# A change to a kernel

A Trainium2 kernel in raw Bass. Each change is traced through the code before it is run; then its result is given, and at the end why.

## The inputs

From the reference program:

~~~python
D_MODEL = 1024
BATCH = 1
SEQ = 512
DEPTH = 2
MIX_WIDTH = D_MODEL
A_WIDTH = MIX_WIDTH // 2
B_WIDTH = MIX_WIDTH - A_WIDTH
A_HEADS = 4
A_V_HEAD = A_WIDTH // A_HEADS
A_QK_HEAD = A_V_HEAD // 2
B_HEAD = 64
B_Q_HEADS = B_WIDTH // B_HEAD
B_KV_HEADS = 2
B_REP = B_Q_HEADS // B_KV_HEADS
GRID_W = 64
ROPE_THETA = 10000.0
NUM_BUCKETS = 32
MAX_DISTANCE = 128
Q_BLOCK = 128
EPS = 1e-6
SPLIT_SIZES = [A_WIDTH, A_WIDTH, A_WIDTH, A_WIDTH,
               B_WIDTH, B_KV_HEADS * B_HEAD, B_KV_HEADS * B_HEAD, B_WIDTH]
IN_COLS = sum(SPLIT_SIZES)
SPLIT_POINTS = [int(v) for v in np.cumsum(SPLIT_SIZES)[:-1]]
N_META = 16
BLOCK = 128
A_HEADS_2 = 8
A_HEAD_DIM = 64
IDX_HEADS = 8
IDX_DIM = 64
TOPK_MAX = 256
N_BUCKETS = 32
B_HEADS = 4
B_QK_DIM = 128
B_V_DIM = 256
ROPE_BASE = 10000.0
C_HEADS = 16
C_HEAD_DIM = 64
D_FF = 2816
CONV_WIDTH = 3
A_Q = A_HEADS_2 * A_HEAD_DIM
A_IQ = IDX_HEADS * IDX_DIM
B_QK = B_HEADS * B_QK_DIM
B_V = B_HEADS * B_V_DIM
EVEN_OUT = A_Q + B_V
def setup_inputs(seed=0):
    out = dict(first_inputs(seed))
    for name, value in second_inputs(seed + 1).items():
        if name != "x":
            out[name + "_2"] = value
    return out
def setup_inputs(seed=0):
    import zlib
    import numpy as np
    out = dict(_drawn_inputs(seed))
    spreads = {}
    factors = {'q_norm_g': 7.156,
     'k_norm_g': 6.982,
     'even_gn_gain_2': 3.692,
     'ffn_conv_b_2': 8.0,
     'rel_bias_2': 3.351}
    for name, (base, spread) in spreads.items():
        noise = np.random.default_rng([zlib.crc32(name.encode()), seed]).standard_normal(out[name].shape)
        drawn = base * np.exp(spread * noise) if base else spread * noise
        out[name] = __import__('jax').numpy.asarray(drawn.astype(out[name].dtype))
    for name, factor in factors.items():
        out[name] = (out[name] * factor).astype(out[name].dtype)
    return out
~~~

## The kernel

This version passes the check below. Parts that the changes do not touch are left out, as marked.

~~~python
import math
from contextlib import ExitStack
import numpy as np
import concourse.bass as bass
from concourse import mybir
F32 = mybir.dt.float32
F32R = mybir.dt.float32r
ACT = mybir.ActivationFunctionType
ALU = mybir.AluOpType
AX = mybir.AxisListType
P = 128
D = 1024
KD = D // P
SEQ = 512
NB1 = SEQ // P
META = 16
TOK = META + SEQ
NB2 = -(-TOK // P)
PAD = NB2 * P
FRONT = 272
EPS = 1e-6
DEPTH = 2
A_HEADS, A_DV, A_DQK = 4, 128, 64
# ... lines 24 to 32 left out
R_HEADS, R_DK, R_DV = 4, 128, 256
# ... lines 34 to 49 left out
        self.sem, self.base = sem, COUNT_START
    def at(self, n):
        return self.base + n
# ... lines 53 to 80 left out
    before = (n[:, None] < n[None, :]).astype(f)
# ... lines 82 to 89 left out
def open_core(nc, ctx, dram):
# ... lines 91 to 96 left out
    def sb(name, shape, dt=F32, side=None, into=ctx):
        tile = into.enter_context(nc.sbuf_tensor(own(name), shape, dt, side=side))
        if -(-4 * math.prod(shape[1:]) // ROW_UNIT) % 2:
            into.enter_context(nc.sbuf_tensor(own("row_pad"), [P, ROW_UNIT // 4], F32, side=side))
        return tile
    def ps(name, shape, into=ctx):
        return into.enter_context(nc.psum_tensor(own(name), shape, F32))
    def count(name):
        counter = Count(ctx.enter_context(nc.semaphore(name)))
        c.counters.append(counter)
        return counter
    c.sb, c.ps, c.count = sb, ps, count
# ... lines 109 to 111 left out
    c.eye, c.may_see, c.rank_mask, c.logit_mask, c.before, c.from_key_on, c.flip = (
        c.square[:, i, :] for i in range(7))
# ... lines 114 to 144 left out
    c.mixed = count("mixed")
# ... lines 146 to 173 left out
    c.first_summed = count("first_summed")
# ... lines 175 to 192 left out
    c.inner_hi = count("inner_hi")
    c.qk_taken = count("qk_taken")
# ... lines 195 to 200 stand in the diff
    c.z_exp = count("z_exp")
    c.z_log = count("z_log")
    c.plus_made = count("plus_made")
    c.plus_hi = count("plus_hi")
    c.plus_lo_dve = count("plus_lo_dve")
    c.plus_lo_pool = count("plus_lo_pool")
    c.rest_ready = count("rest_ready")
    c.stick_made = count("stick_made")
    c.y_hi = count("y_hi")
    c.y_lo = count("y_lo")
# ... lines 211 to 227 left out
        count(name) for name in ("index_keys", "index_added", "rank_step", "bias_first", "bias_next", "bias_rest"))
# ... lines 229 to 232 left out
        count(name) for name in ("tables_landed", "lines_stored", "lines_repeated", "bias_landed"))
# ... lines 234 to 257 left out
        product, seg, i, _ = self.list[g]
# ... lines 259 to 265 left out
        c, product = self.c, self.list[g][0]
# ... lines 267 to 274 left out
        c, product = self.c, self.list[g][0]
# ... lines 276 to 280 left out
        c, product = self.c, self.list[g][0]
# ... lines 282 to 287 left out
        c, product = self.c, self.list[g][0]
# ... lines 289 to 294 left out
def stream(c, pe, bank, times, blocks=4):
# ... lines 296 to 298 left out
    def __init__(self, eng, counter, start=0):
        self.eng, self.counter, self.n = eng, counter, start
# ... lines 301 to 322 left out
def wide_tile(pe, out, weight, w_hi, w_lo, act_hi, act_lo, chunks, split, before_chunk=None, between=None):
    banks = out if isinstance(out, tuple) else joining_banks(out, split)
# ... lines 325 to 334 left out
def row_tile(pe, out, at, u, v, w_hi, w_lo, act_hi, act_lo, chunks, before_chunk=None, between=None):
# ... lines 336 to 351 left out
def product_stage(c, product, acts, split, ring, ahead, solo=False):
# ... lines 353 to 437 left out
def led_product_stage(c, product, src, tokens, gain, split, update=None, side=None, opened=False, total=None, summed=False, held=None,
# ... lines 439 to 448 left out
    SUMS, COLUMNS = 6, 7
# ... lines 450 to 463 left out
    with ExitStack() as stage:
# ... lines 465 to 469 left out
        norm = Rstd(c, stage, lambda k: src[:, k, :], tokens, squares=side.room_for_squares() if side is not None else None, total=total, whole=True,
                    spread=wide if spread is None else spread, side=None if held is None else "right", summed=summed, held=held,
                    tree=update.mix if update is not None else None)
        parts = Parts(c, stage if held is None else held, src, tokens, gain, room=whole, side=None if held is None else "right")
        last_split = first + n_panels - (1 if held is None else 0)
        banks = c.ps("product_banks", [P, 8 if update is None else COLUMNS, 512], stage)
# ... lines 476 to 505 left out
        with nc.Block() as block:
# ... lines 507 to 593 left out
            def _(pe):
# ... lines 595 to 613 left out
                def open_by_chunk():
# ... lines 615 to 618 left out
                    head, behind = ([at for at in opening if (at < in_first) == early] for early in (True, False))
# ... lines 620 to 687 left out
        self.c, self.x, self.mix = c, x, mix
# ... lines 689 to 705 left out
    mix = update.mix
# ... lines 707 to 712 left out
        norm = Rstd(c, stage, lambda k: halves(psum[k % RING], SEQ), SEQ, columns=False, spread=update.spread, last_on_pe=True, shape=two)
# ... lines 714 to 928 left out
def output_stage(c, last):
    nc = c.nc
    out = c.dram["out"]
    RING, UNITS = 6, 2 * NB1
    with ExitStack() as stage:
        rows = [c.sb(f"out_rows{n}", [P, 512], into=stage) for n in range(UNITS)]
        root, rstd = (c.sb(f"out_{what}", [P, NB1], into=stage) for what in ("root", "rstd"))
# ... lines 936 to 985 left out
    at = lambda t, n: t[:, SEQ * n:SEQ * (n + 1)]
# ... lines 987 to 1011 left out
def diff_stage(c, cell, y, sliding, neg_lam, lines, late, parts, norm, spare, heads_turn):
# ... lines 1013 to 1019 left out
    T_COUNT, PASSES = 2, 3 * KD
    N_AT, N_END = 2, 2 + 2 * NB1
    late_0 = panels.tiles_before(columns_late)
    first_half, last_half = range(0, PASSES // 2), range(PASSES // 2, PASSES)
    w_hi, w_lo = panel_view(c.hi[a_side], late), panel_view(c.lo[a_side], late)
    with ExitStack() as stage:
        at = lambda t, n: t[:, wide * n:wide * (n + 1)]
        q_hi, q_lo, k_hi, k_lo = ([at(t, n) for t in (c.hi[b_side], c.lo[b_side])] for n in range(4))
        x = [c.sb(f"logits{j}", [P, wide], into=stage) for j in range(4)]
        weights = spare
# ... lines 1030 to 1035 left out
        mixed = c.ps("mixed", [P, 512], stage)
# ... lines 1037 to 1136 left out
                def mix(n):
                    h, b = units[n]
                    if n == 0:
                        pe.wait_ge(c.dve_took.sem, c.dve_took.at(2))
                    if (h, b) == (2, 0):
                        pe.wait_ge(c.act_took.sem, c.act_took.at(NB1))
                    pe.wait_ge(c.turned_out.sem, c.turned_out.at(n + 1))
                    pe.wait_ge(c.mix_out.sem, c.mix_out.at(n))
                    for t in range(NB1):
                        done = pe.matmul(mixed[:, 0:A_DV], e_turned[n % 2][:, t, :], cell.rows[:, t, AV + A_DV * h:AV + A_DV * (h + 1)],
                                         start=(t == 0), stop=(t == NB1 - 1))
                    done.then_inc(c.mixed.sem, 1)
# ... lines 1149 to 1249 left out
    for counter, n in ((c.staged_hi, 2 * A), (c.staged_lo, 2 * A), (c.scores_ready, 2 * U), (c.logits_made, 2 * U), (c.exp_made, 2 * U),
                       (c.weights_made, U), (c.turned, U), (c.turned_out, U), (c.mixed, U), (c.mix_out, U), (c.dve_step, 2 * U),
                       (c.rows_cleared, 4), (c.dve_took, T_COUNT), (c.act_took, NB1)):
# ... lines 1253 to 1256 left out
    return [("N", t, 0, 256) for t in range(tiles)]
# ... lines 1258 to 1279 left out
    into = Product(c, KD, 256, [Segment(1, columns(weight_in, 0, 256), T_tiles(), spread_into(qk_tile, SEQ)),
                                Segment(3, columns(weight_in, 2048, 256), N_tiles(NB1), scaled_rows_into(rows, start=BQ)),
                                Segment(2, columns(weight_in, 256, 256), T_tiles(), spread_into(lambda p, j: qk_tile(p + 1, j), SEQ)),
                                Segment(2, columns(weight_in, 2816, 256), T_tiles(), spread_into(gate_tile, SEQ)),
                                Segment(1, columns(weight_in, 1024, 256), N_tiles(NB1), scaled_rows_into(rows, start=AV)),
                                Segment(2, columns(weight_in, 1536, 256), N_tiles(NB1), scaled_rows_into(rows, start=AG, func=ACT.Silu))])
# ... lines 1286 to 1308 left out
        self.sums, self.root, self.rstd = (c.sb(f"rope_{what}", [P, NB1, self.HEADS], into=stage) for what in ("sums", "root", "rstd"))
        self.vectors = c.sb("lambda_vectors", [P, 4, A_DQK], into=stage)
        self.product = c.sb("lambda_product", [P, A_DQK], into=stage)
# ... lines 1312 to 1392 left out
        for counter, n in ((c.load_done, 64), (c.rope_squared, NB1), (c.rope_summed, NB1), (c.rope_root, 1), (c.rope_normed, NB1),
                           (c.rope_part, 2 * NB1), (c.rope_made, NB1), (c.dots_made, 2), (c.powers_made, 1), (c.dve_step, 2 + 2 * NB1)):
            counter.base += n
def heads_stage(c, layer, lam_init, cell, y, y_parts, out, out_product, turn):
    nc = c.nc
    H, PAIRS, HALVES = B_HEADS, B_HEADS // 2, (slice(0, B_D), slice(B_D, P))
# ... lines 1399 to 1411 left out
        sums, log, rstd = (c.sb(f"subln_{what}", [P, NB1, A_HEADS], into=stage) for what in ("sums", "log", "rstd"))
        scores = [c.ps(f"heads_scores{j}", [P, SEQ], stage) for j in range(2)]
        logits = [c.ps(f"heads_logits{j}", [P, SEQ], stage) for j in range(2)]
        mixed = [c.ps(f"heads_mixed{j}", [P, SEQ], stage) for j in range(2)]
        banks = ["pair0", "keys", "max0", "max1", "pair1", "max2", "pair2", "max3", "max4", "pair3", "max5", "first0", "max6", "first1",
                 "max7", "first2", "first3"]
        def bank_of(use):
            return turn[banks.index(use) % 2]
# ... lines 1420 to 1470 left out
                def mix(h, t):
                    if t == 0:
                        pe.wait_ge(c.head_out.sem, c.head_out.at(h - 1))
                    pe.wait_ge(c.keys_exp.sem, c.keys_exp.at(NB1 * h + t + 1))
                    first = B_D if h % 2 == 0 else 0
                    done = pe.matmul(mixed[h % 2][:], values[:, t, h // PER_GROUP, first:first + P], e[:, NB1 * (h % 2) + t, :],
                                     start=(t == 0), stop=(t == NB1 - 1))
                    if t == NB1 - 1:
                        done.then_inc(c.head_mixed.sem, 1)
# ... lines 1480 to 1684 left out
    for counter, n in ((c.load_done, 16), (c.head_turned, 1 + PAIRS), (c.head_hi, H), (c.head_lo, H), (c.keys_hi, 2 * B_KV), (c.keys_lo, 2 * B_KV),
                       (c.query_copied, H), (c.head_scored, NB1 * H), (c.max_found, NB1 * H), (c.max_turned, H),
                       (c.max_row, H), (c.keys_scored, NB1 * H), (c.keys_exp, NB1 * H), (c.head_mixed, H), (c.head_inverse, H),
                       (c.act_step, H), (c.gate_scaled, H), (c.head_out, H), (c.y_hi, PAIRS),
                       (c.y_lo, PAIRS - 1), (c.first_squared, NB1), (c.first_summed, NB1), (c.first_log, 2), (c.first_rstd, 1),
                       (c.first_gate, NB1), (c.first_made, A_HEADS), (c.first_turned, A_HEADS), (c.first_hi, A_HEADS), (c.first_lo, A_HEADS)):
# ... lines 1691 to 1726 left out
def selected_stage(c, cell, mask, sliding, columns_bias, values, spare):
    nc = c.nc
    H, HALVES, MAX_ROW = A2_HEADS, (slice(0, 64), slice(64, P)), (64, 0)
# ... lines 1730 to 1753 left out
        def rows_of(h):
            return HALVES[h % 2]
# ... lines 1756 to 1820 left out
                def mix(h, t):
                    if h == 0 and t == 0:
                        pe.wait_ge(c.values_placed.sem, c.values_placed.at(1))
                    if t == 0:
                        pe.wait_ge(c.head_out.sem, c.head_out.at(h - 1))
                    pe.wait_ge(c.keys_exp.sem, c.keys_exp.at(2 * h + 1 + min(t, 1)))
                    k, u, at = seen(t) - t * P, max(t * P, META), 64 * (h % 2)
                    pe.matmul(mixed[h % 2][:, u - META:], values[0:k, t, h // 2, at:at + P],
                              e[h % 2][0:k, Stick.stored(t, u):Stick.stored(t, u) + TOK - u], start=(t == 0), stop=(t == NB2 - 1),
                              skip_group_check=True)
# ... lines 1831 to 2089 left out
def joined_product_stage(c, product, first, rest, parts, split, ahead):
    nc, panels = c.nc, c.panels
    FIRST, REST, RING = 4, 8, 2
# ... lines 2093 to 2173 left out
class IndexSide(Side):
# ... lines 2175 to 2177 left out
    HALVES = (slice(0, 64), slice(64, P))
# ... lines 2179 to 2274 left out
    def add_unit(self, dve, n):
# ... lines 2276 to 2278 left out
        if h == 0:
            u, weight = b * P, self.cell.iw[:, b, 0:1]
# ... lines 2281 to 2321 left out
    def pool(self, pool):
        c = self.c
        last = [c.zeroed, 2]
# ... lines 2325 to 2332 left out
        def query_low(h):
            rows, slot = self.HALVES[h % 2], self.query[h % 4]
# ... lines 2335 to 2387 left out
def retention_stage(c, rows, y, next_panel):
# ... lines 2389 to 2392 left out
    scale = (1.0, float(np.float32(R_DK ** -0.5)))
    with ExitStack() as stage:
        used = 1 - next_panel % 2
        slot = [t[:, PAD * n:PAD * (n + 1)] for t in (c.hi[used], c.lo[used]) for n in range(3)]
# ... lines 2397 to 2403 left out
        root, rstd, shift = ([c.sb(f"group_{name}{j}", [P, NB2], into=stage) for j in range(2)] for name in ("root", "rstd", "shift"))
        turn = c.ps("ret_turn", [P, 1024], stage)
        scores = [c.ps(f"ret_scores{j}", [P, 1024], stage) for j in range(2)]
        mixed = [c.ps(f"ret_mixed{j}", [P, 512], stage) for j in range(2)]
        def result(h, b):
            return rows[:, b, R_DV * h:R_DV * (h + 1)]
# ... lines 2410 to 2413 left out
        with nc.Block() as block:
# ... lines 2415 to 2419 left out
            def _(pe):
# ... lines 2421 to 2442 left out
                def mix(h, b):
                    n = NB2 * h + b
                    pe.wait_ge(c.logits_made.sem, c.logits_made.at(NB2 * h + b + 1))
                    pe.wait_ge(c.mix_out.sem, c.mix_out.at(n - 1))
                    for t in range(b + 1):
                        at = offset[t] + (b - t) * P
                        done = pe.matmul(mixed[n % 2][:, 0:R_DV], decayed[h % 2][:, at:at + P],
                                         rows[:, t, RV + R_DV * h:RV + R_DV * (h + 1)], start=(t == 0), stop=(t == b))
                    done.then_inc(c.mixed.sem, 1)
# ... lines 2452 to 2635 left out
class Stick:
# ... lines 2637 to 2639 left out
    BANK = 432
    WIDE = 512 + 2 * BANK
    FIRST = 912
# ... lines 2643 to 2651 left out
    def banks(psum, part):
        return psum[:, 0, 0:512] if part == 0 else psum[:, 1:3, 0:Stick.BANK]
    @staticmethod
    def of(tile, part):
        return tile[:, 0:512] if part == 0 else tile[:, 512:Stick.WIDE].rearrange("p (b n) -> p b n", b=2)
# ... lines 2657 to 2663 left out
def odd_tiles(first):
    tiles, taken = [], {"H": 0, "N": 0}
    for group in range(S_HEADS // 4):
        for third, m in ODD_ORDER:
            kind = "N" if third == 2 else "H"
# ... lines 2669 to 2673 left out
def odd_stage(c, into, q, taken, ahead):
    nc, panels = c.nc, c.panels
    first = into.first
    tile_0 = panels.tiles_before(first)
    starts = block_starts(TOK)
# ... lines 2679 to 2692 stand in the diff
        return [tiles[n] for n in PLAN.get((h, slot), ())]
    def panel_behind(h):
        group, m = divmod(h + 2, GROUP)
        if m == 3 or not (0, 1) <= (group, m) <= (H // GROUP - 1, 1):
            return None
        return first + 3 * group + 2 + m
    def panel_free(panel):
        return max(tile.n for tile in tiles if tile.panel == panel - 2) + 1
    with ExitStack() as stage:
        parts, norm = ahead.parts, ahead.norm
# ... lines 2703 to 2713 stand in the diff
        keys_all = c.sb("stick_keys_all", [P, P], F32R, into=stage)
        keys_under = c.sb("stick_keys_under", [P, P], F32R, into=stage)
        never = c.sb("stick_never", [P, P], F32R, into=stage)
        never_last = c.sb("stick_never_last", [P, META], F32R, into=stage)
        allowed = c.sb("stick_allowed", [P, META], into=stage)
        z = [c.ps(f"stick_z{j}", [P, 3, 512], stage) for j in range(2)]
# ... lines 2720 to 2726 stand in the diff
                return lead_banks[tile.n % len(lead_banks)]
            return mixed if tile.n < PER_GROUP and tile.n % 2 == 0 else product
        HALVES = (slice(0, 64), slice(64, P))
# ... lines 2730 to 2736 stand in the diff
            return q[n][rows, 2 * tile.group + tile.j, :]
        def wait_tile(eng, tile):
# ... lines 2739 to 2746 stand in the diff
                for g in range(first, first + 3 * H // GROUP):
                    panels.load(sp, g + 2)
            @block.scalar
            def _(act):
# ... lines 2751 to 2758 stand in the diff
                            done = act.activation(queries_of(tile, n, rows), taken_of(tile)[rows, :], ACT.Copy)
                        done.then_inc(c.qk_hi.sem, 1)
                def take_all(h, slot):
                    for tile in tiles_in(h, slot):
                        take(tile)
# ... lines 2764 to 2766 left out
                def key_high(h):
                    if h >= H:
                        return
                    (keys,) = (tile for tile in tiles if (tile.kind, tile.group, tile.j, tile.half) == ("K", h // GROUP, (h // 2) % 2, 1))
                    act.wait_ge(c.qk_taken.sem, c.qk_taken.at(keys.taken_before + 1))
                    act.wait_ge(c.z_ready.sem, c.z_ready.at(2 * (h - 1)))
                    for rows in (HALVES[h % 2], HALVES[1 - h % 2]):
# ... lines 2774 to 2781 stand in the diff
                panels.hi(act, first + 1)
                norm.act_inverse(act, sums, sums[:, 1528:1536])
                act.preload_act_table_set("natural_log_exp_and_others")
                act.activation(eye[:], c.eye, ACT.Copy).then_inc(c.stick_constants.sem, 1)
                act.activation(keys_on[:], c.from_key_on, ACT.Copy, scale=-8.0).then_inc(c.stick_constants.sem, 1)
                act.activation(keys_all[:], c.ones[:], ACT.Copy, scale=-8.0).then_inc(c.stick_constants.sem, 1)
                act.wait_ge(c.rstd_ready.sem, c.rstd_ready.at(1))
                for n in range(LEAD):
                    take(tiles[n])
                    if n == 3:
                        key_high(0)
# ... lines 2793 to 2826 stand in the diff
                                dve.wait_ge(c.qk_lo.sem, c.qk_lo.at(2 * (2 * tile.group + tile.j)))
                            elif tile.kind == "K" and tile.group > 1:
                                dve.wait_ge(c.k_low.sem, c.k_low.at(GROUP * (tile.group - 2) + 2 * tile.j + 2))
                        at = token_half(tile.half)
                        dve.tensor_tensor(taken_of(tile)[:, at], bank_of(tile)[:, 0:at.stop - at.start], norm.spread[:, at],
                                          ALU.mult).then_inc(c.qk_taken.sem, 1)
                def take_all(h, slot):
# ... lines 2834 to 2843 stand in the diff
                chain = Chain(dve, c.dve_step)
                chain.step(dve.tensor_scalar(allowed[:], c.before[:, P - META:P], c.before[:, P - META:P - META + 1], None,
                                             ALU.subtract))
                dve.tensor_scalar(never_last[:], allowed[:], 1.0, -NEVER, ALU.subtract, ALU.mult).then_inc(c.stick_constants.sem, 1)
                dve.tensor_scalar(keys_under[:], c.from_key_on, 1.0, 8.0, ALU.subtract, ALU.mult).then_inc(c.stick_constants.sem, 1)
                panels.lo(dve, first + 1)
                dve.wait_ge(c.rstd_ready.sem, c.rstd_ready.at(1))
                for n in range(LEAD):
# ... lines 2852 to 2864 stand in the diff
                        dve.wait_ge(c.plus_lo_pool.sem, c.plus_lo_pool.at(new))
                        dve.wait_ge(c.plus_lo_dve.sem, c.plus_lo_dve.at(new))
                        for part in range(2):
                            dve.wait_ge(c.z_ready.sem, c.z_ready.at(2 * new + part + 1))
# ... lines 2869 to 2874 stand in the diff
                            done = dve.scalar_tensor_tensor(out=Stick.of(x, part), in0=Stick.banks(z[new % 2], part), scalar=0.125,
                                                            in1=Stick.of(x, part), op0=ALU.mult, op1=ALU.max)
                            if part == 0:
                                done.then_inc(c.plus_made.sem, 1)
                            else:
                                chain.step(done)
                        for t in (3, 2, 1):
                            to, by = (Stick.stored(b, (t + 1) * P) for b in (t, t + 1))
                            n = TOK - (t + 1) * P
                            done = dve.tensor_tensor(x[:, to:to + n], x[:, to:to + n], x[:, by:by + n], ALU.add)
                            if t > 1:
                                chain.step(done)
                            else:
                                done.then_inc(c.plus_made.sem, 1)
# ... lines 2889 to 2895 stand in the diff
            @block.gpsimd
            def _(pool):
                last = [c.zeroed, 2]
                def after_last(counter, n):
                    pool.wait_ge(last[0].sem, last[0].at(last[1]))
                    last[:] = counter, n
                def low(tile):
                    if tile.kind == "Q" and tile.half == 1:
                        m = 2 * tile.group + tile.j
                        pool.wait_ge(c.qk_hi.sem, c.qk_hi.at(m + 1))
                        for n, rows in enumerate(HALVES):
                            after_last(c.qk_lo, 2 * m + n + 1)
                            pool.tensor_tensor(queries_of(tile, n, HALVES[1 - n]), taken_of(tile)[rows, :],
                                               queries_of(tile, n, rows).bitcast(F32), ALU.subtract).then_inc(c.qk_lo.sem, 1)
                def key_low(h):
                    if h < H:
# ... lines 2912 to 2914 left out
                        pool.tensor_tensor(k_low[h % 2][rows, :], key_of(h), k_twice[h % 2][rows, :].bitcast(F32),
                                           ALU.subtract).then_inc(c.k_low.sem, 1)
# ... lines 2917 to 2923 left out
                        key_low(0)
                        key_low(1)
# ... lines 2926 to 2932 stand in the diff
                    if new < H:
                        pool.wait_ge(c.plus_hi.sem, c.plus_hi.at(2 * new + 2))
                        after_last(c.plus_lo_pool, new + 1)
                        pool.tensor_tensor(Stick.of(plus_lo[new % 2], 1), Stick.of(soft, 1),
                                           Stick.of(plus_hi[new % 2], 1).bitcast(F32), ALU.subtract).then_inc(c.plus_lo_pool.sem, 1)
            @block.tensor
            def _(pe):
                split, last = [], [None]
                def wait_taken(tile):
                    took = c.v_taken if tile.kind == "N" else c.qk_taken
                    pe.wait_ge(took.sem, took.at(tile.taken_before + 1))
                def run_all(h, slot):
                    for tile in tiles_in(h, slot):
                        run(tile)
                def run(tile):
# ... lines 2948 to 2955 left out
                    for chunk in range(KD):
                        if tile.n == 0 and chunk >= AHEAD:
                            parts.wait(pe, chunk)
                        for x, (w, a) in enumerate(((w_hi, parts.hi), (w_hi, parts.lo), (w_lo, parts.hi))):
                            begin, end = chunk == 0 and x == 0, chunk == KD - 1 and x == 2
                            if tile.kind == "N":
                                at = starts[tile.j]
                                done = pe.matmul(out[:, 0:256], a[:, chunk, at:at + P], w[:, chunk, :], start=begin, stop=end,
                                                 skip_group_check=True)
# ... lines 2965 to 2969 left out
                def score(h):
# ... lines 2971 to 2975 left out
                    pe.wait_ge(c.qk_lo.sem, c.qk_lo.at(h + 1))
# ... lines 2977 to 2983 stand in the diff
                                out = z[h % 2][:, bank, place % 512:place % 512 + n]
                                keys = slice(starts[t], starts[t] + P)
                                for part_of in (k_twice, k_low):
                                    pe.matmul(out, part_of[h % 2][:, keys], q[h % 2][:, at, u:u + n], start=not started,
                                              stop=False, skip_group_check=True)
# ... lines 2989 to 2992 left out
                        done.then_inc(c.z_ready.sem, 1)
                def add_up(h, part):
                    if part == 0:
                        pe.wait_ge(c.plus_lo_dve.sem, c.plus_lo_dve.at(h + 1))
                        pe.wait_ge(c.plus_lo_pool.sem, c.plus_lo_pool.at(h + 1))
                    for bank in ((0,), (1, 2))[part]:
                        for t, u, n, place in Stick.PIECES[bank]:
                            out = z[h % 2][:, bank, place % 512:place % 512 + n]
                            for by in (t, t + 1):
# ... lines 3002 to 3006 left out
                                for x in (plus_hi, plus_lo):
                                    done = pe.matmul(out[:, v_0 - u:n], (keys_on if by == t else later)[:],
                                                     x[h % 2][:, at:at + u + n - v_0], start=False, stop=(x is plus_lo),
# ... lines 3010 to 3046 stand in the diff
    c.dve_step.base += 1 + 3 * H
    c.stick_constants.base += 6
    c.v_taken.base += 5 * H // GROUP
    c.qk_taken.base += 8 * H // GROUP
    c.qk_hi.base += 2 * H // GROUP
    c.qk_lo.base += H
# ... lines 3053 to 3062 stand in the diff
    with ExitStack() as layer:
        q = [c.sb(f"q_{part}", [P, KD, TOK], F32R, into=layer) for part in ("hi", "lo")]
        odd_stage(c, into, q, taken, ahead)
# ... lines 3066 to 3085 left out
class Rstd:
# ... lines 3087 to 3113 left out
    def dve_tree(self, dve):
# ... lines 3115 to 3117 left out
        for n, half in enumerate((4, 2, 1)):
# ... lines 3119 to 3122 left out
            dve.tensor_tensor(out, a, b, ALU.add).then_inc(c.paired.sem, 1)
            if extra:
                a, b = self.extra_squares[:, 0:half, :], self.extra_squares[:, half:2 * half, :]
                out = a if half > 1 else self.total[:, 0:extra].rearrange("p (k n) -> p k n", k=1)
                dve.tensor_tensor(out, a, b, ALU.add).then_inc(c.paired.sem, 1)
    def pool_add(self, pool, k):
# ... lines 3129 to 3132 left out
        else:
            pool.wait_ge(c.sum_added.sem, c.sum_added.at(self.pending + k))
            pool.tensor_tensor(total, total, self.squares[k % 2], ALU.add).then_inc(c.sum_added.sem, 1)
    def pe_sums(self, pe, sums, columns=None):
# ... lines 3137 to 3152 left out
        if self.columns:
            for t, u in enumerate(self.starts):
                for square, start, stop in parts:
                    done = pe.matmul(columns[:, t:t + 1], square[:, u:u + P], c.ones[:, 0:1], start=start, stop=stop,
                                     skip_group_check=True)
# ... lines 3158 to 3180 left out
class Parts:
# ... lines 3182 to 3184 left out
    def act_hi(self, act, k):
        c = self.c
        act.activation(self.hi[:, k, 0:self.tokens], self.src[:, k, :], ACT.Copy,
                       scale=c.gains[:, self.gain, k:k + 1]).then_inc(c.norm_hi.sem, 1)
# ... lines 3189 to 3240 left out
def ffn_layer(c, layer, products, own, ahead=None, last=None):
# ... lines 3242 to 3252 left out
    def taken(psum, split):
# ... lines 3254 to 3415 left out
def two_blocks(nc, dram):
    with ExitStack() as ctx:
# ... lines 3418 to 3436 left out
        with ExitStack() as layer:
            taken = c.sb("q_taken", [P, TOK], into=layer)
# ... lines 3439 to 3442 left out
        with ExitStack() as end:
            last = LastNorm(c, end)
# ... lines 3445 to 3465 left out
~~~

## The check

Each version is built for the chip and then run in the instruction-level simulator with its race detector on. The run must end, and the outputs must be finite and agree with the reference within bounds. A version can fail by a data race, a semaphore race, a deadlock, NaN or inf, wrong values, a read of memory that it has not written, or a refusal by the build. The simulator fills memory that was never written with NaN and refuses most reads of bytes that still belong to an earlier tile. The race detector takes semaphore waits and drains, with what follows from them, as order. Queue order serves between TensorE's matmuls and transposes, except in the row-tile case below; on another engine it does not order a compute instruction's write after an earlier compute instruction's read, whatever the distance. It also counts as data races, when nothing orders them, two engines on one PSUM bank and 32-partition quadrant, reads included; two matmuls from different row tiles of one tiling mode into one bank and quadrant; and two Pool instructions in which different Q7 cores both read or both write the same 16 partitions, the cores being counted from each operand's start partition. A wait on an engine's compute instruction covers its earlier compute instructions. Most reads of SBUF or PSUM bytes last written under another tensor's name are refused, padding included.

## Change 1, to the kernel above

~~~diff
--- before.py
+++ after.py
@@ -195,6 +195,9 @@
     c.qk_hi = count("qk_hi")
     c.qk_lo = count("qk_lo")
     c.v_taken = count("v_taken")
+    c.first_half, c.first_sum = count("first_half"), count("first_sum")
+    c.v_hi, c.y_half, c.y_sum = count("v_hi"), count("y_half"), count("y_sum")
+    c.stick_hi, c.stick_lo = count("stick_hi"), count("stick_lo")
     c.stick_constants = count("stick_constants")
     c.z_ready = count("z_ready")
     c.z_bounded = count("z_bounded")
@@ -2679,14 +2682,14 @@
     tiles = odd_tiles(first)
     H, GROUP, PER_GROUP = S_HEADS, 4, 13
     LEAD = 6
-    AFTER_FIRST, AFTER_REST, AFTER_MIX, AFTER_SCORE = range(4)
-    PLAN = {(-2, AFTER_SCORE): (6,), (-1, AFTER_SCORE): (7, 8),
-            (0, AFTER_FIRST): (9,), (0, AFTER_REST): (10,), (0, AFTER_MIX): (11,), (0, AFTER_SCORE): (12,)}
+    AFTER_FIRST, AFTER_REST, AFTER_SCORE, AFTER_MIX = range(4)
+    PLAN = {(-2, AFTER_MIX): (6,), (-1, AFTER_MIX): (7, 8),
+            (0, AFTER_FIRST): (9,), (0, AFTER_REST): (10,), (0, AFTER_SCORE): (11,), (0, AFTER_MIX): (12,)}
     for group in range(1, H // GROUP):
         n = PER_GROUP * group
         for h in range(GROUP * group - 3, GROUP * group + 1):
-            for slot in (AFTER_FIRST, AFTER_REST, AFTER_MIX, AFTER_SCORE):
-                if slot != AFTER_REST or h == GROUP * group - 3:
+            for slot in (AFTER_FIRST, AFTER_REST, AFTER_SCORE, AFTER_MIX):
+                if slot != AFTER_SCORE or h == GROUP * group - 3:
                     PLAN[h, slot] = (n,)
                     n += 1
     def tiles_in(h, slot):
@@ -2703,11 +2706,10 @@
         norm.spread = c.sb("rstd_spread", [P, TOK], into=stage)
         k = c.sb("k", [P, 4, TOK], into=stage)
         k_twice, k_low = ([c.sb(f"{name}{n}", [P, TOK], F32R, into=stage) for n in range(2)] for name in ("k_twice", "k_low"))
-        v = [c.sb(f"v{j}", [P, NB2, 256], into=stage) for j in range(2)]
+        v = [c.sb(f"v{j}", [P, NB2, GROUP, P], F32R, into=stage) for j in range(2)]
         soft = c.sb("soft", [P, Stick.WIDE], into=stage)
         plus_hi = [c.sb(f"plus_hi{j}", [P, Stick.WIDE], F32R, into=stage) for j in range(2)]
         plus_lo = [c.sb(f"plus_lo{j}", [P, Stick.WIDE], F32R, into=stage) for j in range(2)]
-        weight = [c.sb(f"stick{j}", [P, Stick.WIDE], into=stage) for j in range(2)]
         norm.squares = [soft[:, 0:TOK], soft[:, TOK:2 * TOK]]
         eye = c.sb("stick_eye", [P, P], F32R, into=stage)
         keys_on = c.sb("stick_keys_on", [P, P], F32R, into=stage)
@@ -2720,7 +2722,8 @@
         mixed = c.ps("stick_mixed", [P, 512], stage)
         product = c.ps("product", [P, 512], stage)
         sums = z[0][:].rearrange("p b n -> p (b n)")
-        first_queries = product[:, 384:512].rearrange("p (a n) -> p a n", a=KD)
+        first_heads = (product[:, FRONT:FRONT + KD * META], product[:, FRONT + KD * META:512])
+        first_summed = k[:, 1, 0:KD * META]
         lead_banks = [product[:], mixed[:], *(z[1][:, n, :] for n in range(3))]
         def bank_of(tile):
             if tile.n < LEAD:
@@ -2730,7 +2733,7 @@
         def taken_of(tile):
             if tile.kind == "K":
                 return k[:, 2 * (tile.group % 2) + tile.j, :]
-            return weight[1][:, 0:TOK] if (tile.group, tile.j) == (0, 1) else taken
+            return k[:, 3, :] if (tile.group, tile.j) == (0, 1) else taken
         def key_of(h):
             return k[HALVES[h % 2], (h // 2) % 4, :]
         def queries_of(tile, n, rows):
@@ -2739,8 +2742,28 @@
             eng.wait_ge(c.product_ready.sem, COUNT_START + tile_0 + tile.n + 1)
         def rows_of(h):
             return slice(64 * (h % 2), 64 * (h % 2) + 64)
+        def other_rows_of(h):
+            return rows_of(h + 1)
+        def first_of(h):
+            return z[0][:, 0, 0:META] if h == H - 1 else first_heads[h % 2][:, META * (h // 2):META * (h // 2 + 1)]
+        def first_sums_of(h):
+            return first_summed[rows_of(h), 0:KD * META if h % 2 == 0 else (KD - 1) * META]
         def y_of(part, h):
             return q[part][rows_of(h), h // 2, META:TOK]
+        def mixed_behind(h):
+            return 0 <= h < H - 2 and h % GROUP == 0
+        def mixed_at_once(h):
+            return 0 <= h < H - 2 and h % GROUP > 0
+        def value_of(part, tile):
+            return v[tile.group % 2][:, tile.j, :, 64 * part:64 * part + 64]
+        def summed_of(h):
+            return k[rows_of(h), 2 * ((h // GROUP) % 2), 0:SEQ]
+        def weight_of(h, part):
+            return Stick.banks(z[h % 2], part)
+        def weight_hi_of(h, part):
+            return Stick.of(plus_hi[h % 2], part)
+        def weight_lo_of(h, part):
+            return Stick.of(plus_lo[h % 2], part)
         with nc.Block() as block:
             @block.sync
             def _(sp):
@@ -2751,8 +2774,8 @@
                 def take(tile):
                     if tile.kind == "N":
                         wait_tile(act, tile)
-                        act.activation(v[tile.group % 2][:, tile.j, :], bank_of(tile)[:, 0:256], ACT.Copy,
-                                       scale=norm.rstd[:, tile.j:tile.j + 1]).then_inc(c.v_taken.sem, 1)
+                        act.activation(value_of(0, tile), bank_of(tile)[:, 0:256].rearrange("p (h n) -> p h n", h=GROUP), ACT.Copy,
+                                       scale=norm.rstd[:, tile.j:tile.j + 1]).then_inc(c.v_hi.sem, 1)
                     elif tile.kind == "Q" and tile.half == 1:
                         act.wait_ge(c.qk_taken.sem, c.qk_taken.at(tile.taken_before + 1))
                         for n, rows in enumerate(HALVES):
@@ -2774,8 +2797,18 @@
                         act.activation(k_twice[h % 2][rows, :], key_of(h), ACT.Copy).then_inc(c.k_twice.sem, 1)
                 def last_exp(h, part):
                     act.wait_ge(c.rest_ready.sem, c.rest_ready.at(2 * h + part + 1))
-                    act.activation(Stick.of(weight[h % 2], part), Stick.banks(z[h % 2], part), ACT.Exp,
-                                   scale=0.125).then_inc(c.stick_made.sem, 1)
+                    act.activation(weight_of(h, part), weight_of(h, part), ACT.Exp, scale=0.125).then_inc(c.stick_made.sem, 1)
+                    act.wait_ge(c.stick_made.sem, c.stick_made.at(2 * h + part + 1))
+                    act.activation(weight_hi_of(h, part), weight_of(h, part), ACT.Copy).then_inc(c.stick_hi.sem, 1)
+                def half_result(h):
+                    act.wait_ge(c.mixed.sem, c.mixed.at(h + 1))
+                    act.activation(summed_of(h), mixed[other_rows_of(h), :], ACT.Copy).then_inc(c.y_half.sem, 1)
+                def half_first():
+                    for h in (0, 1):
+                        act.activation(first_sums_of(h), first_heads[h][other_rows_of(h), :], ACT.Copy).then_inc(c.first_half.sem, 1)
+                def half_last():
+                    act.activation(first_summed[rows_of(H - 1), (KD - 1) * META:KD * META], first_of(H - 1)[other_rows_of(H - 1), :],
+                                   ACT.Copy).then_inc(c.first_half.sem, 1)
                 for chunk in range(AHEAD, KD):
                     parts.act_hi(act, chunk)
                     norm.act_square(act, chunk)
@@ -2793,34 +2826,52 @@
                         key_high(1)
                 panel_high(first + 2)
                 for h in range(-2, H):
+                    if mixed_behind(h - 1):
+                        half_result(h - 1)
                     if h >= 0:
                         last_exp(h, 0)
                     take_all(h, AFTER_FIRST)
                     if h >= 0:
                         key_high(h + 2)
+                    if h == H - 1:
+                        half_result(H - 2)
+                        half_first()
+                    if h >= 0:
                         last_exp(h, 1)
                     take_all(h, AFTER_REST)
-                    take_all(h, AFTER_MIX)
                     new = h + 2
                     if new < H:
                         x = soft
                         for part in range(2):
                             act.wait_ge(c.z_bounded.sem, c.z_bounded.at(2 * new + part + 1))
                             act.activation(Stick.of(x, part), Stick.of(x, part), ACT.Exp).then_inc(c.z_exp.sem, 1)
+                    take_all(h, AFTER_SCORE)
+                    if new < H:
                         for part in range(2):
                             act.wait_ge(c.z_exp.sem, c.z_exp.at(2 * new + part + 1))
                             act.activation(Stick.of(x, part), Stick.of(x, part), ACT.Ln, bias=c.ones[:, 0:1]).then_inc(c.z_log.sem, 1)
-                    take_all(h, AFTER_SCORE)
+                    take_all(h, AFTER_MIX)
                     if panel_behind(h) is not None:
                         panel_high(panel_behind(h))
                     if new < H:
                         for part in range(2):
                             act.wait_ge(c.plus_made.sem, c.plus_made.at(2 * new + part + 1))
+                            if new >= 2:
+                                act.wait_ge(c.mixed.sem, c.mixed.at(new - 1))
                             act.activation(Stick.of(plus_hi[new % 2], part), Stick.of(x, part), ACT.Copy).then_inc(c.plus_hi.sem, 1)
+                    if mixed_at_once(h):
+                        half_result(h)
+                half_result(H - 1)
+                half_last()
             @block.vector
             def _(dve):
                 def take(tile):
-                    if tile.kind != "N":
+                    if tile.kind == "N":
+                        dve.wait_ge(c.v_hi.sem, c.v_hi.at(tile.taken_before + 1))
+                        dve.scalar_tensor_tensor(out=value_of(1, tile), in0=bank_of(tile)[:, 0:256].rearrange("p (h n) -> p h n", h=GROUP),
+                                                 scalar=norm.rstd[:, tile.j:tile.j + 1], in1=value_of(0, tile).bitcast(F32),
+                                                 op0=ALU.mult, op1=ALU.subtract).then_inc(c.v_taken.sem, 1)
+                    else:
                         wait_tile(dve, tile)
                         if tile.half == 0:
                             if tile.kind == "Q" and tile.group:
@@ -2834,10 +2885,17 @@
                     for tile in tiles_in(h, slot):
                         take(tile)
                 def result(h):
-                    dve.wait_ge(c.mixed.sem, c.mixed.at(h + 1))
-                    dve.tensor_copy(y_of(0, h), mixed[rows_of(h), :]).then_inc(c.y_hi.sem, 1)
+                    y = summed_of(h)
+                    dve.wait_ge(c.y_half.sem, c.y_half.at(h + 1))
+                    dve.tensor_tensor(y, mixed[rows_of(h), :], y, ALU.add).then_inc(c.y_sum.sem, 1)
+                    dve.wait_ge(c.y_sum.sem, c.y_sum.at(h + 1))
+                    dve.tensor_copy(y_of(0, h), y).then_inc(c.y_hi.sem, 1)
                     dve.wait_ge(c.y_hi.sem, c.y_hi.at(h + 1))
-                    dve.tensor_tensor(y_of(1, h), mixed[rows_of(h), :], y_of(0, h).bitcast(F32), ALU.subtract).then_inc(c.y_lo.sem, 1)
+                    dve.tensor_tensor(y_of(1, h), y, y_of(0, h).bitcast(F32), ALU.subtract).then_inc(c.y_lo.sem, 1)
+                def weight_low(h, part):
+                    dve.wait_ge(c.stick_hi.sem, c.stick_hi.at(2 * h + part + 1))
+                    dve.tensor_tensor(weight_lo_of(h, part), weight_of(h, part), weight_hi_of(h, part).bitcast(F32),
+                                      ALU.subtract).then_inc(c.stick_lo.sem, 1)
                 for chunk in range(AHEAD, KD):
                     parts.dve_lo(dve, chunk)
                 dve.tensor_scalar(never[:], c.before, 1.0, -NEVER, ALU.subtract, ALU.mult).then_inc(c.stick_constants.sem, 1)
@@ -2852,13 +2910,22 @@
                     take(tiles[n])
                 panels.lo(dve, first + 2)
                 for h in range(-2, H):
+                    if mixed_behind(h - 1):
+                        result(h - 1)
+                    if h >= 0:
+                        weight_low(h, 0)
                     take_all(h, AFTER_FIRST)
+                    if h == H - 1:
+                        result(H - 2)
+                        for n in (0, 1):
+                            dve.wait_ge(c.first_half.sem, c.first_half.at(n + 1))
+                            dve.tensor_tensor(first_sums_of(n), first_heads[n][rows_of(n), :], first_sums_of(n),
+                                              ALU.add).then_inc(c.first_sum.sem, 1)
+                    if h >= 0:
+                        weight_low(h, 1)
                     if h > -2 and panel_behind(h - 1) is not None:
                         panels.lo(dve, panel_behind(h - 1))
                     take_all(h, AFTER_REST)
-                    if h >= 1:
-                        result(h - 1)
-                    take_all(h, AFTER_MIX)
                     new = h + 2
                     if new < H:
                         x = soft
@@ -2869,6 +2936,7 @@
                             dve.tensor_scalar(Stick.of(x, part), Stick.banks(z[new % 2], part), 0.125, 40.0, ALU.mult,
                                               ALU.min).then_inc(c.z_bounded.sem, 1)
                     take_all(h, AFTER_SCORE)
+                    take_all(h, AFTER_MIX)
                     if new < H:
                         for part in range(2):
                             dve.wait_ge(c.z_log.sem, c.z_log.at(2 * new + part + 1))
@@ -2889,7 +2957,14 @@
                         dve.wait_ge(c.plus_hi.sem, c.plus_hi.at(2 * new + 1))
                         dve.tensor_tensor(Stick.of(plus_lo[new % 2], 0), Stick.of(x, 0), Stick.of(plus_hi[new % 2], 0).bitcast(F32),
                                           ALU.subtract).then_inc(c.plus_lo_dve.sem, 1)
+                    if mixed_at_once(h):
+                        result(h)
                 result(H - 1)
+                last = first_summed[rows_of(H - 1), (KD - 1) * META:KD * META]
+                first_queries = first_summed.rearrange("p (a n) -> p a n", a=KD)
+                dve.wait_ge(c.first_half.sem, c.first_half.at(3))
+                dve.tensor_tensor(last, first_of(H - 1)[rows_of(H - 1), :], last, ALU.add).then_inc(c.first_sum.sem, 1)
+                dve.wait_ge(c.first_sum.sem, c.first_sum.at(3))
                 dve.tensor_copy(q[0][:, :, 0:META], first_queries).then_inc(c.y_hi.sem, 1)
                 dve.wait_ge(c.y_hi.sem, c.y_hi.at(H + 1))
                 dve.tensor_tensor(q[1][:, :, 0:META], first_queries, q[0][:, :, 0:META].bitcast(F32), ALU.subtract)
@@ -2926,7 +3001,7 @@
                 for h in range(-2, H):
                     if h >= 0:
                         key_low(h + 2)
-                    for slot in (AFTER_FIRST, AFTER_REST, AFTER_MIX, AFTER_SCORE):
+                    for slot in (AFTER_FIRST, AFTER_REST, AFTER_SCORE, AFTER_MIX):
                         for tile in tiles_in(h, slot):
                             low(tile)
                     new = h + 2
@@ -2977,7 +3052,7 @@
                     pe.wait_ge(c.k_twice.sem, c.k_twice.at(2 * h + 2))
                     pe.wait_ge(c.k_low.sem, c.k_low.at(h + 1))
                     for part in range(2):
-                        pe.wait_ge(c.stick_made.sem, c.stick_made.at(2 * (h - 2) + part + 1))
+                        pe.wait_ge(c.stick_lo.sem, c.stick_lo.at(2 * (h - 2) + part + 1))
                         for bank in ((0,), (1, 2))[part]:
                             started = False
                             for t, u, n, place in Stick.PIECES[bank]:
@@ -3010,37 +3085,44 @@
                                                      skip_group_check=True)
                     done.then_inc(c.rest_ready.sem, 1)
                 def mix(h):
-                    pe.wait_ge(c.stick_made.sem, c.stick_made.at(2 * h + 2))
+                    pe.wait_ge(c.stick_lo.sem, c.stick_lo.at(2 * h + 2))
                     pe.wait_ge(c.v_taken.sem, c.v_taken.at(NB2 * (h // GROUP + 1)))
-                    pe.wait_ge(c.y_lo.sem, c.y_lo.at(h - 1))
-                    value = v[(h // GROUP) % 2]
-                    head = slice(64 * (h % GROUP), 64 * (h % GROUP) + 64)
+                    pe.wait_ge(c.y_sum.sem, c.y_sum.at(h))
+                    value = v[(h // GROUP) % 2][:, :, h % GROUP, :]
+                    weights = plus_hi[h % 2], plus_lo[h % 2]
                     for t in BLOCKS2:
                         u = max(t * P, META)
                         at = Stick.stored(t, u)
-                        pe.matmul(mixed[rows_of(h), u - META:], value[:, t, head], weight[h % 2][:, at:at + TOK - u],
-                                  start=(t == 0), stop=(t == NB2 - 1), skip_group_check=True)
+                        for n, x in enumerate(weights):
+                            pe.matmul(mixed[:, u - META:], value[:, t, :], x[:, at:at + TOK - u],
+                                      start=(t == 0 and n == 0), stop=(t == NB2 - 1 and n == 1), skip_group_check=True)
                     wait_taken(last[0])
-                    pe.matmul(first_queries[rows_of(h), h // 2, :], value[:, 0, head], weight[h % 2][:, Stick.FIRST:Stick.FIRST + META],
-                              start=False, stop=True, skip_group_check=True).then_inc(c.mixed.sem, 1)
+                    for n, x in enumerate(weights):
+                        done = pe.matmul(first_of(h), value[:, 0, :], x[:, Stick.FIRST:Stick.FIRST + META],
+                                         start=(h == H - 1 and n == 0), stop=(h == H - 1 and n == 1), skip_group_check=True)
+                    done.then_inc(c.mixed.sem, 1)
                 for n in range(LEAD):
                     if n == 2:
                         norm.pe_sums(pe, sums, sums[:, 1528:1536])
                     run(tiles[n])
                 pe.wait_ge(c.stick_constants.sem, c.stick_constants.at(6))
                 for h in range(-2, H):
+                    if mixed_behind(h - 1):
+                        mix(h - 1)
                     if h >= 0:
                         add_up(h, 0)
                     run_all(h, AFTER_FIRST)
+                    if h == H - 1:
+                        mix(H - 2)
                     if h >= 0:
                         add_up(h, 1)
                     run_all(h, AFTER_REST)
-                    if h >= 1:
-                        mix(h - 1)
-                    run_all(h, AFTER_MIX)
                     if h + 2 < H:
                         score(h + 2)
                     run_all(h, AFTER_SCORE)
+                    if mixed_at_once(h):
+                        mix(h)
+                    run_all(h, AFTER_MIX)
                 mix(H - 1)
         norm.close()
         parts.close()
@@ -3053,10 +3135,13 @@
     c.zeroed.base += 2
     c.k_twice.base += 2 * H
     c.k_low.base += H
-    for counter in (c.z_ready, c.z_bounded, c.z_exp, c.z_log, c.plus_made, c.plus_hi, c.rest_ready, c.stick_made):
+    for counter in (c.z_ready, c.z_bounded, c.z_exp, c.z_log, c.plus_made, c.plus_hi, c.rest_ready, c.stick_made, c.stick_hi, c.stick_lo):
         counter.base += 2 * H
-    for counter in (c.plus_lo_dve, c.plus_lo_pool, c.mixed, c.y_lo):
+    for counter in (c.plus_lo_dve, c.plus_lo_pool, c.mixed, c.y_lo, c.y_half, c.y_sum):
         counter.base += H
+    c.v_hi.base += 5 * H // GROUP
+    c.first_half.base += 3
+    c.first_sum.base += 3
     c.y_hi.base += H + 1
 def odd_layer(c, products, taken, ahead, ahead_stage):
     into, out = products
~~~

### Trace

1. The diff, hunk by hunk.
 - Counters: `first_half`, `first_sum`, `v_hi`, `y_half`, `y_sum`, `stick_hi`, `stick_lo` are added.
 - Slots: AFTER_SCORE and AFTER_MIX swap, and PLAN follows.
 - SBUF: `v` becomes `[P, NB2, GROUP, P]` F32R twice; both `weight` tiles go.
 - PSUM: `first_queries` becomes `first_heads`, two 128-column pieces of `product`; the sums go to `k[:, 1]`.
 - `taken_of` for Q(0,1) moves from `weight[1]` to `k[:, 3, :]`.
 - Helpers are added. `weight_of` is z in PSUM; weight hi and lo overwrite `plus_hi` and `plus_lo`.
 - ACT: N takes go to `v_hi`, `last_exp` works in place, half results appear.
 - DVE: low value parts, `weight_low`, new results.
 - Pool: slot order only.
 - PE: `score` waits on `stick_lo`; `mix` has M=128 with hi and lo, and new positions.
 - Bases are raised.

2. Space. Old `v`: 2×5×256×4 = 10240 bytes. New: 2×5×512×4 = 20480. The removed weights are 2×1376×4 = 11008. Net growth is negative, so space closes.

3. `first_heads`: FRONT = 272, KD·META = 128, so columns 272:400 and 400:512. The second piece holds 112 columns, 7 heads of odd parity; h = 15 uses `z[0][:, 0, 0:16]`. N tiles use `product` columns 0:256. Q and K tiles with half 0 or 1 use at most 272 columns if a token half is 272 or less (528 = 272+256 or 256+272), matching FRONT. No overlap.

4. Accumulation of `first_of`: h < 15 uses `start=False` throughout. Is the first write into columns 272:512 an overwrite? A `start` in `product` from a tile clears the bits of the whole bank and all four quadrants, per the Trainium skill's PSUM page, data kept. Tile 12 and those before it write columns below 272 only. So the first matmul of a head finds clear bits and overwrites; the second (lo) adds if no `start` in that bank comes between the two. They are adjacent, so the sum holds. Each head has its own 16 columns. `wait_taken(last[0])` guards the bank against a reader on another engine.

5. That wait now matters for N tiles: `took = c.v_taken` is incremented by DVE after the ACT hi part, and DVE waits `v_hi` at `taken_before + 1`. ACT and DVE reads of the bank are therefore ordered. DVE's N take has no `wait_tile`, but `v_hi` implies it. The wait for `v` slot reuse: group g+2 writes `v[g%2]` in heads 4(g+2)-3 and later, e.g. group 2 during h = 5..8, while group 0's mixing ended with `mix(3)`, which runs at h = 3. ACT's `half_result(3)` at h = 3 waits `mixed.at(4)`. Closed.

6. Mix order. `mixed_behind(h)`: h in 0, 4, 8, 12. `mixed_at_once`: 1, 2, 3, 5, 6, 7, 9, 10, 11, 13. Then `mix(14)` inside h = 15 and `mix(15)` last. PE sequence: 0 at the start of h = 1; 1 in h = 1; 2, 3; 4 at the start of h = 5; 13 in h = 13; 14 in h = 15. At h = 14, `mixed_behind(13)` is false. Each head is mixed once in order, so `mixed` counts agree.

7. Score reuses z: `score(h+2)` writes `z[h%2]` after `stick_lo.at(2h+1)` and `at(2h+2)`, i.e. `weight_low` finished reading the PSUM. ACT's hi copy precedes `stick_lo`. At h = 14 there is no score into z[0], so `first_of(15)` in z[0] bank 0 is written by `mix(15)` after `stick_lo.at(32)`, whose DVE instruction follows `weight_low(14, ·)`. Its `start=True` is correct.

8. Does `weight_hi_of(h, 0)` overwrite `plus_hi` while PE still reads it? `last_exp(h, 0)` waits `rest_ready.at(2h+1)`, incremented at the end of `add_up(h, 0)`. Part 0 holds columns 0:512 and part 1 columns 512:1376. `add_up(h, 1)` works on banks 1 and 2; do those sums read part 0 of `plus_hi`? Its operand starts at `at`, from `Stick.stored(by, ...)` for `by` in (t, t+1); the suffix accumulation `x[to] += x[by]` runs t = 3, 2, 1, and t = 0 is not summed. Part 0's `plus_made` fires before the tree adds, so part 0 must be disjoint from blocks 1..4: it is block 0's first 512 columns, and FIRST = 912 is inside part 1. Block 0 has 512 columns from META plus 32 at FIRST, so `stored(0, 16) = 0`. `add_up(h, 1)` for t = 0's first columns at 912 uses that place; blocks 1..4 (400+272+144+16 = 832) and the 32 fill all 864. So bank 1,2 pieces read part 1 only. Conversely `add_up(h, 0)` reads t = 0 and t+1 = 1, i.e. part 1, which `last_exp(h, 1)` overwrites only after `rest_ready.at(2h+2)`. Closed.

9. `plus_lo` likewise: `weight_low(h, 0)` waits `stick_hi.at(2h+1)`, behind `rest_ready`. Pool's write of `plus_lo` part 1 for head h+2 waits only `plus_hi.at(2(h+2)+2)`; ACT issues that `plus_hi` after `mixed.at(new-1) = at(h+1)`, so `mix(h)` has read both. DVE's part 0 waits `plus_hi` as well.

10. Does that `mixed` wait deadlock? At ACT iteration h, new = h+2 needs `mix(h)` done, for every h from 0 to 13. For h = 0: `plus_hi` for head 2 needs `mixed.at(1)`, i.e. `mix(0)`. PE issues it at the start of h = 1, before `add_up(1, 0)`, after `score(2)` and h = 0's tiles. `mix(0)` waits `stick_lo.at(2)` (DVE h = 0), `v_taken.at(5)`, `y_sum.at(0)`. The group-0 N tiles are among tiles 0..12, all taken by (0, AFTER_MIX), which ACT and DVE execute before `plus_hi`. PE's h = 0 end needs only takes and scores. Closed. For h = 1: `mix(1)` comes after `run_all(1, AFTER_SCORE)`, and waits `y_sum.at(1)`, from DVE `result(0)` at the start of h = 1, fed by ACT `half_result(0)` there. AFTER_MIX tiles on PE follow `mix(h)`; ACT takes them before `plus_hi`, DVE before its tree: no cycle, since `mix(1)` waits nothing after those. `mix(2)` waits `y_sum.at(2)`: DVE `result(1)` at the end of h = 1, after `plus_lo_dve`; ACT `half_result(1)` after `plus_hi`. No reverse wait.

11. Lengthy wait at h = 4: ACT `plus_hi` for head 6 needs `mix(4)`, which PE issues at the start of h = 5, behind `run_all(4, ...)`. `mix(4)` needs `v_taken.at(10)` for group 1, whose tiles 13..25 occupy h = 1..4: 4·3+1 = 13, ending at (4, AFTER_MIX). It also needs `y_sum.at(4)` from `result(3)` at h = 3. Fine. h = 12 is the same; h = 13 uses `mix(13)` at once, before `plus_hi` for head 15. At h = 15, `mix(14)` needs `y_sum.at(14)`, from `result(13)`, h = 13. ACT `half_result(14)` precedes `last_exp(15, 1)`, PE `mix(14)` precedes `add_up(15, 1)`. It holds.

12. PSUM bank conflicts: ACT reads `mixed[other_rows]`, DVE then reads the own rows after `y_half`. The next mix waits `y_sum.at(h)`. `half_first` reads `product` after `mixed.at(15)`; PE's `mix(15)` writes z[0], not `product`. DVE waits `first_half.at(n+1)`: ACT's head-1 read takes rows 0:64 of `product` while DVE for n = 0 reads rows 0:64 (`rows_of(0)`) after `first_half.at(1)`. Is ACT's second read ordered against DVE's first? ACT for h = 0 reads `other_rows_of(0)`. Here `rows_of(h + 1)` for h = 0 gives 64:128, and for h = 1 gives 0:64. So ACT's second read covers partitions 0:64 of the `product` bank, while DVE's first add reads partitions 0:64 of the same bank, released by `first_half` reaching 1 only. The second ACT increment is awaited only for n = 1. ACT issues the two activations back to back, and no wait stands between DVE's n = 0 add and ACT's h = 1 copy.

13. Could anything else order that pair? DVE reaches n = 0 after `result(14)`, which waits `y_half.at(15)`, issued by ACT before `half_first`; that gives no cover for the second copy. ACT's second copy waits nothing from DVE. The Trainium skill's PSUM page lists ScalarE reading with VectorE reading one bank and quadrant as a collision, disjoint columns included; the check counts reads too. Quadrants 0 and 1 of `product` are shared, so the pair is unordered on every schedule.

14. Remaining places. `k[:, 3, :]` for Q(0,1): K(0,1) uses `k[:, 1]`, group 1's K(1,1) uses slot 3 later, with DVE's `qk_lo` wait partly in left-out lines. `summed_of(h)` uses slot 0 or 2 of its group; `key_of(h)` for heads 4g and 4g+1 sits in slots 2(g%2), read by key_high and key_low well before most results, but `result(0)` at h = 1 writes `k[0:64, 0]`, with head 0's key long consumed. `first_summed` in slot 1 is used at h = 15, after group 2's keys. These add no earlier certain fault.

15. Forecast: the ordering of slots, `mixed`, `stick_lo` and `plus_hi` should hold, and the likeliest first failure is the unordered PSUM read pair of `half_first` against the DVE add of head 0 in `product`.

Verdict before the run: it fails with a data race (chance of passing: 10 in 100).

### Result

The version failed with a data race.

~~~text
PsumBankConflict: PSUM bank conflict (core 0): DVE READ(product) and the earlier Activation READ(product) both use PSUM bank 7, partitions 0-31, and nothing orders them: the earlier instruction is Activation instruction #1234 and engine DVE is only synchronized with Activation instructions through #1233.
Prior Instruction I-18196 : ACT Activation out=[dt.float32@k_set+135696:[[2112, 64], [1, 112]]] in=[dt.float32@product_set+400:[[512, 64], [1, 112]], 0, 1, 0] func=ActivationFunctionType.Copy  update:S[first_half]++1
Current Instruction I-18793 : DVE TensorTensor wait:S[first_half]>=9 out=[dt.float32@k_set+528:[[2112, 64], [1, 128]]] in=[dt.float32@product_set+272:[[512, 64], [1, 128]], dt.float32@k_set+528:[[2112, 64], [1, 128]]] op=AluOpType.add  update:S[first_sum]++1
~~~

## Trying a fix

Steps 12 and 13 found this: Activation I-18196 is the head-1 copy in `half_first`, DVE I-18793 the head-0 add, whose `first_half>=9` covers only the head-0 copy. The repair must cover both copies before either add; `first_half.at(2)` does so and keeps the change's layout.

~~~diff
--- before.py
+++ after.py
@@ -2919,5 +2919,5 @@
                         result(H - 2)
                         for n in (0, 1):
-                            dve.wait_ge(c.first_half.sem, c.first_half.at(n + 1))
+                            dve.wait_ge(c.first_half.sem, c.first_half.at(2))
                             dve.tensor_tensor(first_sums_of(n), first_heads[n][rows_of(n), :], first_sums_of(n),
                                               ALU.add).then_inc(c.first_sum.sem, 1)
~~~

With `first_half.at(2)` both Activation reads of `product` end before the DVE adds. Both copies are issued without waiting for those adds, so no cycle arises, and no count or base moves. `half_last` is already covered by `at(3)`. What remains is a hidden fault: the new use of `k[:, 3, :]` for Q(0,1) rests partly on the left-out tile order, and the simulator stopped before the final copies. Chance of passing: 84 in 100.

The patched version passed the check.

The pass, not on a chip, confirms the raised wait and finds no second fault. "The repair must cover both copies before either add" is too strong: ACT waiting on `first_sum.at(1)` before its second copy would also separate the pair. The cure gives up the overlap of the head-0 add with the head-1 copy; the n = 1 wait is unchanged. "What remains is a hidden fault" did not come true; the `k[:, 3, :]` worry rested partly on left-out lines.

## Why change 1 failed

The check's rule decides: two engines that read one PSUM bank and 32-partition quadrant need an order between them, though their columns are disjoint. Before the change VectorE alone read `first_queries`, after the last head. A run on a chip would be harmed whenever the two reads overlap: the Trainium skill's PSUM page measured a ScalarE read beside a VectorE read of one bank and quadrant raising `PSUM_COLLISION`, with mostly wrong data.

The trace in hindsight. The forecast was right. Step 12 decided it by evaluating `rows_of(h + 1)` for h = 1 as 0:64, and step 13 found no other wait.

Step 1 is false in "two 128-column pieces": the second piece is columns 400:512, 112 wide, as step 3 says. Step 9 is false in "waits only `plus_hi.at(2(h+2)+2)`": the Pool write also passes `after_last(c.plus_lo_pool, new + 1)`, which waits on Pool's previous counter. Step 14 is false in "partly in left-out lines": the `qk_lo` wait and its conditions are printed, and that wait is for Q tiles of group 1 and later, not for K(1,1).

Step 8 rests on left-out lines of `Stick` and of `add_up`, and step 3 on the left-out token halves. The patched version's pass settles, for the simulator, the doubts over deadlock, the `v` and `k` slots and accumulation in `product`.

To carry over. When two engines use one PSUM bank, reads included, work out the partitions of every access and check that any two by different engines in one 32-partition quadrant are ordered. A wait for the copy that feeds an add does not order the add against a later copy in its quadrants.
